# A change to a kernel

A Trainium2 kernel in raw Bass. Each change is traced through the code before it is run; then its result is given, and at the end why.

## The inputs

From the reference program:

~~~python
D_MODEL = 2048
BATCH = 1
SEQ = 512
DEPTH = 2
D_MIX = D_MODEL
BR = D_MIX // 4
CONV_A_WIDTH = 3
ATT_HEADS = 8
ATT_HEAD_DIM = BR // ATT_HEADS
DILATIONS = ((128, 1), (512, 4), (2048, 16))
BLK = 128
REL_BUCKETS = 32
REL_MAX_DIST = 2048
LRU_HEADS = 8
LRU_HEAD_DIM = BR // LRU_HEADS
CONV_C_WIDTH = 4
LRU_C = 8.0
S5_CH = 16
S5_GROUPS = BR // S5_CH
S5_STATE = 64
N_IN = 4 * BR + 4 * BR + 2 * BR + 2 * BR
ALPHA = (2 * DEPTH) ** 0.25
BETA = (8 * DEPTH) ** -0.25
LN_EPS = 1e-5
kernel_name = "hybrid_parallel_conv_dilattn_rglru_s5"
~~~

The reference program's inputs, by name, type and shape:

~~~text
x: float32 [1, 512, 2048]
c: float32 [1, 2048]
rel_bias: float32 [32, 8]
w_ada: float32 [2, 2048, 6144]
b_ada: float32 [2, 6144]
w_in: float32 [2, 2048, 6144]
conv_a: float32 [2, 3, 512]
conv_c: float32 [2, 4, 512]
conv_c_b: float32 [2, 512]
lru_wa: float32 [2, 8, 64, 64]
lru_ba: float32 [2, 512]
lru_wx: float32 [2, 8, 64, 64]
lru_bx: float32 [2, 512]
lru_lambda: float32 [2, 512]
s5_lam_re: float32 [2, 32, 64]
s5_lam_im: float32 [2, 32, 64]
s5_log_dt: float32 [2, 32]
s5_b_re: float32 [2, 32, 64, 16]
s5_b_im: float32 [2, 32, 64, 16]
s5_c_re: float32 [2, 32, 16, 64]
s5_c_im: float32 [2, 32, 16, 64]
s5_d: float32 [2, 512]
s5_w_glu: float32 [2, 512, 512]
s5_b_glu: float32 [2, 512]
w_out: float32 [2, 2048, 2048]
ln_g: float32 [2, 2048]
ln_b: float32 [2, 2048]
~~~

## The kernel

This version passes the check below. Parts that the changes do not touch are left out, as marked.

~~~python
import math
from contextlib import ExitStack
import numpy as np
import concourse.bass as bass
from concourse import mybir
F32 = mybir.dt.float32
F32R = mybir.dt.float32r
I32 = mybir.dt.int32
ALU = mybir.AluOpType
ACT = mybir.ActivationFunctionType
AX_X = mybir.AxisListType.X
P = 128
D = 2048
S = 512
DEPTH = 2
BR = D // 4
KT = D // P
CT = BR // P
ST = S // P
N_IN = 12 * BR
HEADS = 8
HD = BR // HEADS
CH = 16
NS = 64
SQ = 4
TC = P
ALPHA = (2 * DEPTH) ** 0.25
EPS = 1e-5
NEG = -1e30
ROUND = 12582912.0
TWO_PI = 6.2831845
LRU_C = 8.0
GELU_C = math.sqrt(2 / math.pi)
UNITS = ("d_u", "c_x", "q", "k", "v", "c_g", "d_g", "a_c", "a_x", "b_g", "a_g", "a_b")
COLUMN = dict(a_b=0, a_c=1, a_x=2, a_g=3, q=4, k=5, v=6, b_g=7, c_x=8, c_g=9, d_u=10, d_g=11)
HALF = 2 * len(UNITS)
KH = KT // 2
NRAW, NHL = 3, 2
W_OUT = 32
BY_TOKENS = 28
PAIRS_AT = [n for n in range(2, 26) for _ in range(2 if 9 <= n <= 12 or 21 <= n <= 24 else 1)]
OUT_K = (4, 5, 2, 3, 0, 1, 6, 7)
AHEAD_OF_GLU = 6
EARLY_K = [2 * kk + j for kk in OUT_K[:AHEAD_OF_GLU] for j in range(2)]
OP_PLACE = {2 * kk + j: 2 * i + j for i, kk in enumerate(OUT_K) for j in range(2)}
ADA_RING = 4
PRO_RING = 4
PRO_TILES = 2 * KT
EARLY = 4
EARLY_BANK = (5, 6, 0, 1)
EARLY_N = 2 * EARLY
DVE_LO = EARLY_N
KQ = KT // 4
EXTRA_RAW = [sum(n % NRAW == i for n in range(EARLY, EARLY_N)) for i in range(NRAW)]
# ... lines 55 to 65 stand in the diff
ROWS = {}
_n = 0
for _name, _rows in (("conv_a", 12), ("conv_c", 16), ("conv_c_b", 4), ("lru_ba", 4), ("lru_bx", 4),
                     ("lru_lambda", 4), ("s5_d", 4), ("s5_b_glu", 4), ("ln_g", 16), ("ln_b", 16),
                     ("s5_lam_re", 16), ("s5_lam_im", 16)):
    ROWS[_name] = (_n, _rows)
    _n += _rows
N_ROWS = _n
def bucket_of(d):
    if d < 16:
        return d
    return min(31, 16 + int(np.float32(math.log(d / 16) / math.log(128)) * np.float32(16)))
def half_unit(n, first=False):
    if first and n < EARLY:
        return n, 0
    return n // 2, n % 2
def pair_of(n):
    return PAIRS[n % 2], 2 + (n - EARLY) // 2
def unit_end(u, first=False):
    return EARLY + 2 + u // 2 if first and u < EARLY else 2 * u + 1
DRIVE = (((2, 0), (3, 0)), ((4, 1), (7, 0)), ((2, 1), (3, 1)), ((4, 2), (7, 2)))
class Signal:
    def __init__(self, sem, per=0, first=0):
        self.sem, self.per, self.first, self.local = sem, per, first, 0
    def at(self, n, step=0):
        return step * self.per + (self.first + n)
class Line:
    def __init__(self, eng):
        self.eng, self.step, self.last = eng, 0, None
    def __call__(self, ins, sig, n=1):
        ins.then_inc(sig.sem, n)
        sig.local += n
        self.last = sig
        return ins
    def settle(self):
        self.eng.wait_ge(self.last.sem, self.last.at(self.last.local, self.step))
    def enter(self, step, *sigs):
        self.step = step
        for s in sigs:
            s.local = 0
def trunk(nc, A, out):
# ... lines 107 to 109 left out
    with ExitStack() as ctx:
# ... lines 111 to 114 left out
        with ExitStack() as opening_only:
            opening_only.enter_context(nc.sbuf_tensor("op_hi_early", [P, KH, S], F32R))
            pro = opening_only.enter_context(nc.sbuf_tensor("pro", [P, PRO_RING, D], F32))
# ... lines 118 to 127 left out
        ada_in = sb("ada_in", [P, ADA_RING, S])
        ada_acc = sb("ada_acc", [P, 3, S])
        work = sb("work", [P, 20, S])
        with ExitStack() as loop_only:
            def early(name, shape):
                return loop_only.enter_context(nc.sbuf_tensor(name, shape, F32))
            late = early("late", [P, 4, S])
            bias_t = early("bias_t", [P, 2, S])
# ... lines 136 to 166 left out
        u_d, xc, q_t, k_t, v_t = (work[:, i, :] for i in range(5))
        u_swap = work[:, 17, :]
        s5_s = [work[:, 5 + i, :] for i in range(5)]
        s5_cc = s5_s[3][:, 0:256].rearrange("p (i g s) -> p i g s", i=2, g=2)
        s5_raw = s5_s[4][:, 0:256].rearrange("p (i s) -> p i s", i=4)
        w_glu = work[:, 5:9, :]
        v_s = work[:, 10, :].rearrange("p (k d) -> p k d", k=ST)
        prob = work[:, 11:14, :].rearrange("p a b -> p (a b)")
        lru_s = [work[:, 11 + i, :] for i in range(3)]
        p_t = [(work[:, 14, :], work[:, 15, :]), (q_t, k_t)]
        gx = work[:, 16:18, :]
        gt = work[:, 18:20, :]
        silu_d = late[:, :, :]
        ax = xp[:, 3:3 + S]
        gel = s5_s[3]
        glu_w_hi, glu_w_lo = y_round[:, 4:8, :], y_round[:, 0:4, :]
        glu_y_hi, glu_y_lo = y_round[:, 8:12, :], w_lo_x[:, :, :].rearrange("p i (a t) -> p (i a) t", t=S)
        gate_b = work[:, 0:4, :]
        scale_acc = [ada_acc[:, 0, :], ada_acc[:, 1, :], ada_acc[:, 2, :], work[:, 12, :]]
        glu_t = work[:, 14:18, :]
        ln_prev = work[:, 4:12, :].rearrange("p (i a) b -> p i (a b)", i=2)
        ln_last = [v.rearrange("p a b -> p (a b)") for v in (work[:, 14:18, :], ada_in[:, :, :])]
        scaled_pieces = [(t, D // 2 * i, D // 2 * (i + 1)) for t in range(2) for i in range(2)]
        whole_pieces = [(2, 0, D)] + [(3, S * i, S * (i + 1)) for i in range(4)]
        out_hi = [w_hi[:, 0, :], w_hi[:, 1, :], w_hi_x[:, 0, :], w_hi_x[:, 1, :]]
        out_lo = [w_lo[:, 0, :], w_lo[:, 1, :], w_lo_x[:, 0, :], w_lo_x[:, 1, :]]
        def before(n):
            return BY_TOKENS if n == W_OUT - 1 else n + 1 - NHL
        def slot_of(n):
            return {29: 2, 30: 3}.get(n, n % NHL)
        mix = work[:, 13, :]
        scale_sums = work[:, 18, :]
        x_turned = {KH + i: work[:, at, :] for i, at in enumerate((5, 6, 10, 11, 12, 13, 14, 15))}
        hf = work[:, 16:18, :]
        brow = ada_acc[0:HEADS, :, :].rearrange("p a b -> p (a b)")[:, 0:1280].rearrange("p (a b) -> p a b", a=2)
        rows = [late[:, 2 * l, P * l:P * l + 2 * P].rearrange("p (a b) -> p a b", a=2) for l in range(DEPTH)]
        mask_row = late[0:32, 1, P:2 * P]
        dt_row = late[0:16, 1, 2 * P:4 * P]
# ... lines 205 to 214 stand in the diff
        prob_of = [[prob[:, at:at + P * (t + 1)] for t, at in enumerate(P_AT)],
                   [ada_acc[:, 2, 0:P], prob[:, 1280:1536], ada_acc[:, 2, P:S], v_t]]
        TURNS = ((0,), (1, 3), (2,))
        TURN_AT = {0: 0, 1: 0, 3: 3 * P, 2: 0}
        bank = [ctx.enter_context(nc.psum_tensor(f"bank{i}", [P, S], F32)) for i in range(8)]
        const_done = signal("const_done")
        setup_dma = signal("setup_dma")
        row_dma = signal("row_dma")
        turned = signal("turned")
        setup_own = signal("setup_own")
        bias_own = signal("bias_own")
        param_own = signal("param_own")
        setup_dve = signal("setup_dve")
        setup_act = signal("setup_act")
        bias_row = signal("bias_row")
        bias_io = signal("bias_io")
        x_io = signal("x_io")
        out_dma = signal("out_dma")
        pro_in = [signal(f"pro_in{i}") for i in range(PRO_RING)]
        pro_used = signal("pro_used")
        sums_out = signal("sums_out")
        scaled = signal("scaled")
        sum_dma = signal("sum_dma")
        first_lo_done = signal("first_lo_done")
        sums_turned = signal("sums_turned")
        x_kept = signal("x_kept")
        class Layer:
            pass
        layers = []
        in_both = {}
        def both_layers(name, each):
            if name not in in_both:
                in_both[name] = signal(name)
            return Signal(in_both[name].sem, 0, each * len(layers))
        for l in range(DEPTH):
            s, n = Layer(), f"_{l}"
            s.raw_in = [signal(f"raw_in{i}" + n, HALF // NRAW * 16, 0 if l else 16 * EXTRA_RAW[i]) for i in range(NRAW)]
            s.hi_done = signal("hi_done" + n, HALF)
# ... lines 253 to 281 left out
            s.ada_in = [signal(f"ada_in{i}" + n, s.ada // ADA_RING * 16) for i in range(ADA_RING)]
# ... lines 283 to 313 left out
        def state_tiles(ct):
            y_0, y_1 = (y_t[:, bass.ds(ct + 4 * b, 1), :].rearrange("p o t -> p (o t)") for b in (0, 1))
            return [(y_0, y_1), (work[:, 15, :], s5_s[3]), (s5_s[4], k_t), (work[:, 16, :], work[:, 18, :])]
# ... lines 317 to 321 left out
        def _(sp):
            sp.dma_start(c_row, A["c"].rearrange("b (t p) -> (b t) p", p=P)).then_inc(setup_dma.sem, 16)
            sp.dma_start(rel[:, :], A["rel_bias"].rearrange("b h -> h b"),
                         allow_slow_non_contiguous=True).then_inc(setup_dma.sem, 16)
            def raw_load(l, step, n):
                s, (u, half) = layers[l], half_unit(n, l == 0 and step == 0)
                at = step * P + COLUMN[UNITS[u]] * BR
                sp.wait_ge(s.raw_used.sem, s.raw_used.at(n + 1 - NRAW, step))
                if l == 0 and step == 0 and EARLY <= n < EARLY_N:
                    units, quarter = pair_of(n)
                    for i in range(2):
                        at = COLUMN[UNITS[units[i]]] * BR
                        sp.dma_start(raw[:, n % NRAW, S * i:S * (i + 1)].rearrange("p (k n) -> p k n", k=KQ),
                                     w_in_v[0, :, KQ * quarter:KQ * (quarter + 1), at:at + P]).then_inc(s.raw_in[n % NRAW].sem, 16)
                    return
                sp.dma_start(raw[:, n % NRAW, :].rearrange("p (k n) -> p k n", k=KH),
                             w_in_v[l, :, half * KH:(half + 1) * KH, at:at + P])\
                    .then_inc(s.raw_in[n % NRAW].sem, 16)
            def s5_loads(l, step):
                s = layers[l]
                if step:
                    sp.wait_ge(s.c_done.sem, s.c_done.at(SQ, step - 1))
                for i, name in enumerate(("s5_b_re", "s5_b_im")):
                    src = A[name][l].rearrange("(s g) p c -> (g p) s c", g=2)
                    sp.dma_start(s5_raw[:, i, :].rearrange("p (s c) -> p s c", s=SQ),
                                 src[:, step * SQ:(step + 1) * SQ, :]).then_inc(s.s5_in.sem, 16)
                for i, name in enumerate(("s5_c_re", "s5_c_im")):
                    src = A[name][l].rearrange("g c p -> (g c) p")
                    sp.dma_start(s5_raw[:, 2 + i, :], src[step * P:(step + 1) * P, :]).then_inc(s.s5_in.sem, 16)
            RAW_AT = {9: 0, 15: 1, 18: 2, 22: 3, 26: 4, 29: 5, 31: 6}
            def x_load(a, b):
                w = slice(P * a, P * b)
                sp.dma_start(z[:, :, w], x_v[:, :, w]).then_inc(x_io.sem, 16)
            for a in range(PRO_TILES):
                if a == 6:
                    x_load(0, KH)
                if a == 17:
                    s5_loads(0, 0)
                if a in (22, 28):
                    x_load(KH + KQ * (a // 28), KH + KQ * (a // 28 + 1))
                if a in RAW_AT:
                    raw_load(0, 0, RAW_AT[a])
# ... lines 364 to 377 stand in the diff
                def lru_loads(step):
                    if step:
                        sp.wait_ge(s.full[6].sem, s.full[6].at(1, step - 1))
                    for i, name in enumerate(("lru_wa", "lru_wx")):
                        src = A[name][l].rearrange("h i j -> (h i) j")
                        for h in range(2):
                            at = step * P + 64 * h
                            sp.dma_start(lru_w[64 * h:64 * h + 64, i, 64 * h:64 * h + 64], src[at:at + 64, :])\
                                .then_inc(s.mix_in.sem, 16)
                def bias_loads(step):
                    if step:
                        sp.wait_ge(s.to_act.sem, s.to_act.at(2, step - 1))
                    elif l:
                        sp.wait_ge(layers[l - 1].mm_done.sem, layers[l - 1].mm_done.at(W_OUT, CT))
                    for h in range(2):
                        row = bias_rows_d[step * 2 + h, 0, 0:1]
                        src = bass.AP(tensor=bias_rows_d.tensor, offset=row.offset + P - 1,
                                      ap=[[640 - 8, P // 8], [640 - 1, 8], [1, S]])
                        sp.dma_start(bias_t[:, h, :], src).then_inc(s.mix_in.sem, 16)
                def ada_load(a, step, src):
                    sp.wait_ge(s.ada_used.sem, s.ada_used.at(a + 1 - ADA_RING, step))
                    sp.dma_start(ada_in[:, a % ADA_RING, :], src).then_inc(s.ada_in[a % ADA_RING].sem, 16)
                per_place = len(ADA_CHUNKS[l])
                def ada_loads(step, place):
                    for a in range(place * per_place, (place + 1) * per_place):
                        of, part = ADA_CHUNKS[l][a // KT]
# ... lines 404 to 420 stand in the diff
                        if step or n >= NRAW:
                            raw_load(l, step, n)
                        if l and step == 0 and n == NRAW - 1:
                            s5_loads(l, 0)
                            lru_loads(0)
                        if l and step == 0 and n == NRAW:
                            for t in range(2, ST):
                                sp.wait_ge(layers[l - 1].xn.sem, t + 1 + t // (ST - 1))
                                sp.dma_start(xn_v[:, t, :], z[:, t, :]).then_inc(x_io.sem, 16)
                        if l and step == 0 and n == NRAW + 1:
                            bias_loads(0)
                        if step < CT - 1:
                            if n == 12:
                                lru_loads(step + 1)
                            if n == 18:
                                bias_loads(step + 1)
                            if n == 22:
                                s5_loads(l, step + 1)
                        for place, at_half in enumerate(FIRST_ADA_AT):
                            if l == 0 and step == 1 and at_half == HALF + n:
                                ada_loads(0, place)
                        for place, at_half in enumerate(FIRST_ADA_AT if first else ADA_AT):
                            if (at_half if first else max(at_half, 2 - step)) == n:
                                ada_loads(step, place)
                def scale_pair(pair):
                    for a in (2 * pair, 2 * pair + 1):
                        at = 16 * P + S * (a // KT)
                        ada_load(a, CT, w_ada_v[l + 1, a % KT, :, at:at + S])
                for n in range(W_OUT):
                    chunk, kk = n // 8, OUT_K[n % 8]
                    sp.wait_ge(s.raw_used.sem, s.raw_used.at(n + 1 - NRAW, CT))
                    sp.dma_start(raw[:, n % NRAW, :].rearrange("p (k n) -> p k n", k=2),
                                 w_out_v[l, :, 2 * kk:2 * kk + 2, chunk * S:(chunk + 1) * S])\
                        .then_inc(s.raw_in[n % NRAW].sem, 16)
                    for pair in range(CT * KT // 2 if l < DEPTH - 1 else 0):
                        if n == (pair if pair < 2 else PAIRS_AT[pair - 2] + NRAW):
                            scale_pair(pair)
                    if n == NRAW - 1:
                        sp.wait_ge(s.step_end.sem, s.step_end.at(0, CT))
# ... lines 460 to 484 left out
                if l < DEPTH - 1:
                    sp.wait_ge(s.raw_used.sem, s.raw_used.at(W_OUT, CT))
                    for n in range(NRAW):
                        raw_load(l + 1, 0, n)
# ... lines 489 to 491 left out
                else:
                    for i, (t, a, b) in enumerate(whole_pieces):
# ... lines 494 to 498 left out
        def _(pool):
# ... lines 500 to 540 left out
            for l, s in enumerate(layers):
# ... lines 542 to 558 left out
            for i, (t, a, b) in enumerate(scaled_pieces):
# ... lines 560 to 562 left out
        def _(act):
# ... lines 564 to 596 left out
            for l, s in enumerate(layers):
# ... lines 598 to 609 left out
                def split_hi_first(n):
                    loads = n // NRAW + 1 + sum(m % NRAW == n % NRAW for m in range(EARLY, n + 1))
# ... lines 612 to 635 left out
                if l == 0:
# ... lines 637 to 640 left out
                    for n in range(NHL, EARLY):
# ... lines 642 to 644 left out
                    split_hi_first(EARLY)
# ... lines 646 to 648 left out
                    split_hi_first(EARLY + 1)
                    for k in range(KH + KQ, KT):
                        keep(k)
                    split_hi_first(EARLY + 2)
# ... lines 653 to 655 left out
                def act_step(ct, first=False, negate_from=0):
                    def unit(name):
                        u = UNITS.index(name)
                        act.wait_ge(s.mm_done.sem, s.mm_done.at(unit_end(u, first) + 1, ct))
                        return bank[EARLY_BANK[u] if first and u < EARLY else u % 2][:, :], s.free[u % 2]
# ... lines 661 to 707 left out
                    def after(name):
                        u = UNITS.index(name)
                        return EARLY_N - 1 + u // 2 if first and u < EARLY else unit_end(u) + 2
# ... lines 711 to 715 left out
                    for n in range(EARLY_N - 1 if first else 2, HALF):
# ... lines 717 to 742 left out
                        if n == EARLY_N + 2 and first:
# ... lines 744 to 746 left out
                        if n == 13:
                            act.wait_ge(s.full[7].sem, s.full[7].at(2, ct))
                            act.wait_ge(s.pv_done.sem, s.pv_done.at(0, ct))
                            act.activation(work[:, 10, :], bank[7][:, :], ACT.Copy).then_inc(s.free[7].sem, 1)
# ... lines 751 to 812 left out
                for t in range(ST):
                    if l < DEPTH - 1 and t == ST - 1:
                        first_hi(layers[l + 1], 0)
                        first_neg(layers[l + 1], 0)
                        first_hi(layers[l + 1], 1)
                        act.wait_ge(s.scale_sum.sem, 1)
                        act.activation(scale_sums, bank[0][:, :], ACT.Copy).then_inc(s.scale_kept.sem, 1)
                    act.wait_ge(s.var.sem, t + 1)
                    act.activation(mv[:, t, 2:3], mv[:, t, 1:2], ACT.Sqrt, bias=consts[:, 1:2], scale=1.0)\
                        .then_inc(s.std.sem, 1)
                    if l < DEPTH - 1 and t == ST - 1:
                        first_neg(layers[l + 1], 1)
                    for i, (of, a, b) in enumerate(scaled_pieces if l == DEPTH - 1 else ()):
                        if of == t:
                            act.wait_ge(s.xn.sem, i + 1)
                            act.activation(z[:, t, a:b], z[:, t, a:b], ACT.Copy, scale=mv[:, t, 3:4]).then_inc(scaled.sem, 1)
        @block.tensor
        def _(pe):
            def turn(out_, in_, sig):
                n = in_.shape[0]
                return pe.transpose(out_, in_, ident[0:n, 0:n]).then_inc(sig.sem, 1)
            pe.sem_inc(layers[0].mm_done.sem, NHL)
            pe.sem_inc(layers[0].hi_used.sem, NHL)
            pe.wait_ge(const_done.sem, 12)
            pe.wait_ge(setup_dma.sem, 32)
            turn(bank[3][:, 0:KT], c_row, turned)
            def turn_parameters():
                pe.wait_ge(row_dma.sem, 16 * 14 * DEPTH)
                for l in range(DEPTH):
                    turn(bank[0][:, N_ROWS * l:N_ROWS * (l + 1)], rows[l][0:N_ROWS, 0, :], turned)
                    turn(bank[1][:, 48 * l:48 * (l + 1)], rows[l][0:48, 1, :], turned)
                turn(bank[5][:, 0:32], mask_row[:, :], turned)
                pe.wait_ge(setup_own.sem, 1)
                for l in range(DEPTH):
                    turn(bank[4][:, 16 * l:16 * (l + 1)], dt_row[:, P * l:P * (l + 1)], turned)
            pe.wait_ge(setup_dve.sem, 2)
            def pro_tile(a):
                begin, end = max(b for b in (0, *PRO_ENDS) if b <= a), min(b for b in PRO_ENDS if b > a)
                loads = a // PRO_RING + 1 + max(0, (a - KT) // PRO_RING + 1)
                pe.wait_ge(pro_in[a % PRO_RING].sem, 16 * loads)
# ... lines 853 to 859 stand in the diff
                    pe.wait_ge(setup_dve.sem, 3)
                else:
                    pe.wait_ge(layers[0].hs.sem, part)
                pe.wait_ge(sums_out.sem, part + 1)
                for j in range(4):
                    mm = pe.transpose(bank[4][:, P * j:P * (j + 1)], cond_sums[:, part % 2, P * j:P * (j + 1)], ident[:, :])
                mm.then_inc(sums_turned.sem, 1)
            for a in range(KT):
                if a == 8:
                    turn_parameters()
                pro_tile(a)
            for l, s in enumerate(layers):
                def lo_ready(n, step):
                    slot = s.lo_in[n % NHL]
                    pe.wait_ge(slot.sem, slot.at(16 * (n // NHL + 1), step))
                def channel(k):
                    if l:
                        to = bank[3 + k % 4]
                        if k >= 4:
                            pe.wait_ge(s.op_hi.sem, k - 3)
                            if k % 2:
                                pe.wait_ge(s.hf_odd.sem, (k - 5) // 2 + 1)
                            else:
                                pe.wait_ge(s.hf_done.sem, (k - 4) // 2 + 1)
                    else:
                        half, i = k // KH, k % KH
                        to = bank[EARLY_TURN[half][i % len(EARLY_TURN[half])]]
                        pe.wait_ge(x_io.sem, 16 * (k // KQ if half else 1))
                        last = k - 3 if half == 0 else KH - 1
                        if half and i >= 2:
                            pe.wait_ge(x_kept.sem, i - 1)
                        elif last >= 0:
                            pe.wait_ge(s.op_hi.sem, last + 1)
                            if last % 2 or half:
                                pe.wait_ge(s.hf_odd.sem, (last + 1) // 2)
                            if last % 2 == 0 or half:
                                pe.wait_ge(s.hf_done.sem, last // 2 + 1)
                        if half == 0 and i == 2:
                            pe.wait_ge(s.hs.sem, 1)
# ... lines 899 to 901 left out
                def early_pass(n, tiles=()):
                    o = bank[EARLY_BANK[n]][:, :]
                    if n == 0:
                        ahead = [k for k in range(2) if EARLY_TURN[0][k] != 2]
                        for k in ahead:
                            channel(k)
                        turn_sums(0)
                        for k in range(len(ahead), 2):
                            channel(k)
                    pe.wait_ge(s.hi_done.sem, s.hi_done.at(n + 1))
                    for k in range(KH):
                        w = slice(P * k, P * (k + 1))
                        if n == 0:
                            pe.wait_ge(s.op_hi.sem, k + 1)
                        pe.matmul(o, w_hi[:, n % NHL, w], op_hi[k], start=k == 0, stop=False)
                        if n == 0:
                            if k == 0:
                                pe.wait_ge(first_lo_done.sem, n + 1)
                            if k + 2 < KH:
                                channel(k + 2)
                            pe.wait_ge(s.op_lo.sem, k + 1)
                        mm = pe.matmul(o, w_hi[:, n % NHL, w], op_lo[k], start=False, stop=False)
                        if k == KH - 1:
                            mm.then_inc(s.hi_used.sem, 1)
                        if n == 0:
                            mm = pe.matmul(o, w_lo[:, n % NHL, w], op_hi[k], start=False, stop=False)
                            if k == 0:
                                mm.then_inc(s.raw_used.sem, 1)
                            if k == KH - 1:
                                mm.then_inc(s.mm_done.sem, 1)
                        beside(n, k, tiles)
                    if n == 0:
                        return
                    pe.wait_ge(first_lo_done.sem, n + 1)
                    for k in range(KH):
                        w = slice(P * k, P * (k + 1))
                        mm = pe.matmul(o, w_lo[:, n % NHL, w], op_hi[k], start=False, stop=False)
                        if k == 0:
                            mm.then_inc(s.raw_used.sem, 1)
                    mm.then_inc(s.mm_done.sem, 1)
                def beside(n, j, tiles):
                    if j in tiles:
# ... lines 944 to 951 stand in the diff
                            for i, u in enumerate(units) for j in range(KQ)]
                def early_pair(n, tiles=()):
                    pe.wait_ge(s.hi_done.sem, s.hi_done.at(n + 1))
                    pe.wait_ge(s.op_hi.sem, KQ * (pair_of(n)[1] + 1))
                    pe.wait_ge(s.op_lo.sem, KQ * (pair_of(n)[1] + 1))
                    for j, (o, w, k) in enumerate(pair_blocks(n)):
                        pe.matmul(o, w_hi[:, n % NHL, w], op_hi[k], start=False, stop=False)
                        mm = pe.matmul(o, w_hi[:, n % NHL, w], op_lo[k], start=False, stop=False)
                        if j == 2 * KQ - 1:
                            mm.then_inc(s.hi_used.sem, 1)
                        beside(n, j, tiles)
                    pe.wait_ge(first_lo_done.sem, n + 1)
                    for j, (o, w, k) in enumerate(pair_blocks(n)):
# ... lines 965 to 972 stand in the diff
                    pe.wait_ge(s.hi_done.sem, s.hi_done.at(n + 1))
                    for j in range(KQ):
                        two = blocks[j], blocks[KQ + j]
                        pe.wait_ge(s.op_hi.sem, two[0][2] + 1)
                        for o, w, k in two:
                            pe.matmul(o, w_hi[:, n % NHL, w], op_hi[k], start=False, stop=False)
                        if j:
                            pe.wait_ge(s.op_lo.sem, two[0][2])
                            for o, w, k in (blocks[j - 1], blocks[KQ + j - 1]):
                                pe.matmul(o, w_hi[:, n % NHL, w], op_lo[k], start=False, stop=False)
                        else:
                            pe.wait_ge(first_lo_done.sem, n + 1)
                        if j < KQ - 1:
                            for i, (o, w, k) in enumerate(two):
                                mm = pe.matmul(o, w_lo[:, n % NHL, w], op_hi[k], start=False, stop=False)
                                if j == 0 and i == 0:
                                    mm.then_inc(s.raw_used.sem, 1)
                    (o_a, w_a, k), (o_b, w_b, _) = two
                    pe.matmul(o_a, w_lo[:, n % NHL, w_a], op_hi[k], start=False, stop=False)
                    pe.wait_ge(s.op_lo.sem, KT)
                    pe.matmul(o_a, w_hi[:, n % NHL, w_a], op_lo[k], start=False, stop=True)
                    pe.matmul(o_b, w_hi[:, n % NHL, w_b], op_lo[k], start=False, stop=False).then_inc(s.hi_used.sem, 1)
                    pe.matmul(o_b, w_lo[:, n % NHL, w_b], op_hi[k], start=False, stop=True).then_inc(s.mm_done.sem, 1)
                def first_unit():
                    pe.wait_ge(layers[l - 1].xn.sem, ST)
                    for k in range(4):
                        pe.transpose(bank[3 + k][:, P * (ST - 1):S], z[:, ST - 1, P * k:P * (k + 1)], ident[:, :])\
                            .then_inc(s.h_bank.sem, 1)
                    pe.wait_ge(layers[l - 1].xn.sem, ST + 1)
                    pe.wait_ge(s.hi_done.sem, s.hi_done.at(2))
                    for k in range(KT):
                        n, j = k // KH, k % KH
                        w = slice(P * j, P * (j + 1))
                        pe.wait_ge(s.op_hi.sem, k + 1)
                        pe.matmul(bank[0][:, :], w_hi[:, n, w], op_hi[k], start=k == 0, stop=False)
                        if j == 0:
                            pe.wait_ge(s.lo_in[n].sem, 16)
                        if k + 4 < KT:
# ... lines 1011 to 1020 left out
                def step(ct, begun=False):
# ... lines 1022 to 1035 left out
                    def s5_drive(q):
# ... lines 1037 to 1041 left out
                        for i, u in enumerate((u_d, u_swap)):
# ... lines 1043 to 1125 left out
                    put(EARLY_N - 2 if first else 3, s5_turn)
                    put(EARLY_N if first else 6, lru_gates)
                    for q, at in enumerate((EARLY_N - 1 if first else 5, EARLY_N - 1 if first else 5, 12, 12)):
                        put(at, s5_drive, q)
                    put(19, s5_outputs)
                    for t, at in enumerate((10, 10, 12, 13)):
                        put(at, scores, t)
                    put(11 if first else 10, v_turn)
                    for g, (at_turn, at_weigh) in enumerate(((16, 18), (18, 20), (20, 22))):
# ... lines 1135 to 1137 left out
                    if first:
                        for n in range(EARLY_N):
                            if n < EARLY:
                                early_pass(n, PRO_AT[n])
                            elif n == EARLY_N - 2:
                                newest_pair(n)
                            else:
                                early_pair(n, PRO_AT[n] if n < len(PRO_AT) else ())
# ... lines 1146 to 1149 left out
                    for n in range(EARLY_N if first else 2 if begun else 0, HALF):
# ... lines 1151 to 1173 left out
                pro_tiles = iter(range(KT, PRO_TILES))
# ... lines 1175 to 1269 left out
        def branch_loop(dve, l, s, line, own, tt, ts, stt, repeat, second_half=None):
            ADD, SUB, MUL = ALU.add, ALU.subtract, ALU.mult
            pr = {name: at for name, (at, _) in ROWS.items()}
            def dve_step(ct, first=False):
# ... lines 1274 to 1279 left out
                def ada(*counts):
                    n = FIRST_ADA[places[0]] if first else counts[l]
                    places[0] += 1
                    for _ in range(n):
# ... lines 1284 to 1286 left out
                        acc, src = ada_acc[:, chunk, :], ada_in[:, a % ADA_RING, :]
                        dve.wait_ge(s.ada_in[a % ADA_RING].sem, s.ada_in[a % ADA_RING].at(16 * (a // ADA_RING + 1), ct))
# ... lines 1289 to 1292 left out
                            ts(acc, src, cond[:, 0:1], MUL).then_inc(s.ada_used.sem, 1)
                def ada_read():
                    dve.wait_ge(s.full[5].sem, s.full[5].at(8, ct))
                    for i, (of, part) in enumerate(ADA_CHUNKS[l]):
                        to = bass.ds(ct * 4 + part, 4)
                        read = tt(ada_t[:, of, to], bank[5][:, 4 * i:4 * i + 4], ada_b[:, of, to], ADD)
                        if i == len(ADA_CHUNKS[l]) - 1:
                            read.then_inc(s.free[5].sem, 1)
                        else:
                            own(read, s.own)
                def col(name, k=0):
                    return par[:, l, bass.ds(ct + (pr[name] + k), 1)]
                def y_out(branch):
                    return y_t[:, bass.ds(ct + 4 * branch, 1), :].rearrange("p o t -> p (o t)")
                dve.wait_ge(s.s5_in.sem, s.s5_in.at(64, ct))
                own(dve.tensor_copy(s5_k[:, :, :], s5c[:, l, :, bass.ds(ct * SQ, SQ)]), s.own)
                for i in range(2):
                    for g in range(2):
                        c_in = s5_raw[:, 2 + i, :]
                        own(ts(s5_cc[:, i, g, :], c_in, mask[:, 2 * i + g:2 * i + g + 1], MUL), s.own)
                t1 = s5_s[2][:, 0:64].rearrange("p (s c) -> p s c", s=SQ)
                t2 = s5_s[2][:, 64:128].rearrange("p (s c) -> p s c", s=SQ)
                b_re, b_im = (s5_raw[:, i, :].rearrange("p (s c) -> p s c", s=SQ) for i in range(2))
                f_re, f_im = repeat(s5_k[:, 2, :], CH), repeat(s5_k[:, 3, :], CH)
                for i, (u_, v_, op) in enumerate(((b_re, b_im, SUB), (b_im, b_re, ADD))):
                    own(tt(t1, u_, f_re, MUL), s.own)
                    own(tt(t2, v_, f_im, MUL), s.own)
                    for g in range(2):
                        h = slice(64 * g, 64 * g + 64)
                        if i == 0:
                            own(tt(s5_bb[h, 0, :, g, :], t1[h], t2[h], op), s.own)
                        else:
                            own(tt(s5_bb[h, 1, 2:4, g, :], t1[h, 0:2, :], t2[h, 0:2, :], op), s.own)
                            own(tt(s5_bb[h, 1, 0:2, g, :], t1[h, 2:4, :], t2[h, 2:4, :], op), s.bb_done if g else s.own)
                turns = rot[:, 0, :, :]
                j_all = j_row[:, :].unsqueeze(1).to_broadcast([P, SQ, TC])
                own(tt(turns, repeat(s5_k[:, 1, :], TC), j_all, MUL), s.own)
                own(ts(rot[:, 1, :, :], turns, ROUND, ADD, ROUND, SUB), s.own)
                own(tt(turns, turns, rot[:, 1, :, :], SUB), s.own)
                own(stt(rot[:, 1, :, :], turns, -1.0, turns, MUL, ALU.max), s.to_act)
                if first:
                    second_half()
                ada(2, 1)
                ada(2, 1)
                ada(2, 1)
                if not first:
                    ada(2, 1)
                unit_copied(dve, s, "c_x", ct)
                own(ts(xc, xp[:, 3:3 + S], col("conv_c", 12), MUL, col("conv_c_b"), ADD), s.own)
                for k in (2, 1):
                    own(stt(xc, xp[:, k:k + S], col("conv_c", 4 * k), xc, MUL, ADD), s.own)
                own(stt(xc, xp[:, 0:S], col("conv_c"), xc, MUL, ADD), s.xc_done)
                ada(2, 1)
                w_re, w_im, t_ = (v.rearrange("p (a b) -> p a b", a=4) for v in s5_s[0:3])
                states = state_tiles(ct)
                def turns_of(q):
                    return (rot[:, i, q, :].unsqueeze(1).to_broadcast([P, 4, TC]) for i in (1, 0))
                def s5_in(q):
                    cos, sin = turns_of(q)
                    if q == 0:
                        dve.wait_ge(s.from_act.sem, s.from_act.at(1, ct))
                    banks = [b for b, _ in DRIVE[q]]
                    for b, use in DRIVE[q]:
                        dve.wait_ge(s.full[b].sem, s.full[b].at(use + 1, ct))
                    if q == 3:
                        s.free[7].local += 1
                    bu_re, bu_im = (bank[b][:, :].rearrange("p (a b) -> p a b", a=4) for b in banks)
                    own(tt(w_re, bu_re, cos, MUL), s.own)
                    own(tt(t_, bu_im, sin, MUL), s.own)
                    own(tt(w_re, w_re, t_, ADD), s.own)
                    own(tt(w_im, bu_im, cos, MUL), s.free[banks[1]])
                    own(tt(t_, bu_re, sin, MUL), s.free[banks[0]])
                    own(tt(w_im, w_im, t_, SUB), s.own)
                def s5_scan(q):
                    mag = s5_k[:, 0, q:q + 1].to_broadcast([P, TC])
                    cl, sl = rot[:, 1, q, TC - 1:TC], rot[:, 0, q, TC - 1:TC]
                    for c in range(S // TC):
                        i_re, i_im = (0.0, 0.0) if c == 0 else (carry[:, 1:2], carry[:, 3:4])
                        a, b = (v[:, c * TC:(c + 1) * TC] for v in s5_s[0:2])
                        own(dve.tensor_tensor_scan(a, mag, a, i_re, MUL, ADD), s.own)
                        own(dve.tensor_tensor_scan(b, mag, b, i_im, MUL, ADD), s.own)
                        if c < S // TC - 1:
                            e_re, e_im = a[:, TC - 1:TC], b[:, TC - 1:TC]
                            own(tt(carry[:, 0:1], e_im, sl, MUL), s.own)
# ... lines 1377 to 1388 left out
                def score_max(t):
                    for h in range(2):
# ... lines 1391 to 1397 left out
                        own(dve.tensor_tensor_reduce(prob_of[h][t], bank[b][:, at:at + w], bias_t[:, h, S - w:S], 1.0, -3e38,
# ... lines 1399 to 1488 left out
        def _(dve):
# ... lines 1490 to 1592 left out
            def conditioning(part):
                at = KH + KQ * (part - 1) if part else 0
                dve.wait_ge(pro_used.sem, PRO_ENDS[part])
# ... lines 1596 to 1612 left out
            for l, s in enumerate(layers):
# ... lines 1614 to 1631 left out
                def second_half():
                    first_lo(EARLY + 2)
# ... lines 1634 to 1637 left out
                    first_lo(EARLY + 3)
                if l == 0:
# ... lines 1640 to 1644 left out
                    for n in range(NHL, EARLY):
# ... lines 1646 to 1649 left out
                    for n in range(EARLY, EARLY + 2):
# ... lines 1651 to 1671 left out
                def scale_pair(pair):
                    for a in (2 * pair, 2 * pair + 1):
                        c, k, ring = a // KT, a % KT, s.ada_in[a % ADA_RING]
                        src = ada_in[:, a % ADA_RING, :]
# ... lines 1676 to 1817 left out
~~~

## The check

Each version is built for the chip and then run in the instruction-level simulator with its race detector on. The run must end, and the outputs must be finite and agree with the reference within bounds. A version can fail by a data race, a semaphore race, a deadlock, NaN or inf, wrong values, a read of memory that it has not written, or a refusal by the build. The simulator fills memory that was never written with NaN and refuses most reads of bytes that still belong to an earlier tile. The race detector takes semaphore waits and drains, with what follows from them, as order. Queue order serves between TensorE's matmuls and transposes, except in the row-tile case below; on another engine it does not order a compute instruction's write after an earlier compute instruction's read, whatever the distance. It also counts as data races, when nothing orders them, two engines on one PSUM bank and 32-partition quadrant, reads included; two matmuls from different row tiles of one tiling mode into one bank and quadrant; and two Pool instructions in which different Q7 cores both read or both write the same 16 partitions, the cores being counted from each operand's start partition. A wait on an engine's compute instruction covers its earlier compute instructions. Most reads of SBUF or PSUM bytes last written under another tensor's name are refused, padding included.

## Change 1, to the kernel above

~~~diff
--- before.py
+++ after.py
@@ -55,11 +55,12 @@
 PAIRS = ((0, 1), (2, 3))
 PRO_ENDS = (KT, KT + 8, KT + 16)
 TURNED_AT = {(2, 2): 8, (2, 4): 9, (2, 5): 10, (2, 7): 11, (4, 1): 12, (4, 3): 13, (4, 5): 14, (4, 7): 15}
-PRO_AT = ((1, 3, 6), (1, 3, 5), (0, 3, 7), (0, 5), (0, 5), (0, 3, 6))
+PRO_AT = ((0, 1, 3, 6), (2, 5), (0, 3, 7), (0, 3, 7), (2, 6), (0, 3))
+SUMS_AT = {(2, 6): 1, (5, 6): 2}
 EARLY_TURN = ((3, 7, 4), (3, 7))
 REPLICAS = 24
 ADA_CHUNKS = (((0, 32), (1, 0)), ((1, 32),))
-ADA_AT = (1, 2, 4, 5, 6, 7, 8, 10, 11, 13, 14, 17, 19, 22, 22, 23)
+ADA_AT = (1, 2, 4, 5, 6, 7, 8, 10, 12, 13, 14, 17, 19, 22, 22, 23)
 FIRST_ADA_AT = (0, 0, 9, 9, 10, 11, 12, 13, 15, 16, 21, 21, 23, 23, 24, 24)
 FIRST_ADA = (4, 0, 0, 2, 2, 2, 2, 2, 2, 0, 0, 4, 2, 2, 4, 4)
 OWN_STEPS = (169, 168)
@@ -205,10 +206,12 @@
         j_int = late[:, 2, 0:TC].bitcast(I32)
         tmp = late[:, 3, 0:2 * P].rearrange("p (a l b) -> p a l b", a=8, l=DEPTH)
         pro_ring = [pro[:, i, :] for i in range(PRO_RING)]
-        pro_last = [late[:, :, :].rearrange("p a b -> p (a b)"), pro_ring[1], pro_ring[2],
-                    ada_in[:, :, :].rearrange("p a b -> p (a b)")]
-        def pro_slot(a):
-            return (pro_last if a >= PRO_ENDS[1] else pro_ring)[a % PRO_RING]
+        pro_last = [[late[:, 2 * i:2 * i + 2, :].rearrange("p a b -> p (a b)") for i in range(2)], None, None,
+                    [bias_t[:, :, :].rearrange("p a b -> p (a b)"), work[:, 18:20, :].rearrange("p a b -> p (a b)")]]
+        def pro_half(a, i):
+            if a >= PRO_ENDS[1] and pro_last[a % PRO_RING]:
+                return pro_last[a % PRO_RING][i]
+            return pro_ring[a % PRO_RING][:, 2 * S * i:2 * S * (i + 1)]
         c_row, cond_rep = work[0:KT, 0, 0:P], work[:, 1, :].rearrange("p (k r) -> p k r", k=KT)
         cond_sums = work[:, 2:4, :]
         P_AT = [0, 128, 384, 768]
@@ -364,14 +367,14 @@
                 if a >= PRO_RING:
                     sp.wait_ge(pro_used.sem, a - PRO_RING + 1)
                 if a < KT:
-                    sp.dma_start(pro_slot(a).rearrange("p (i n) -> p i n", i=2),
+                    sp.dma_start(pro_ring[a % PRO_RING].rearrange("p (i n) -> p i n", i=2),
                                  w_ada_v[0, a, :, 0:2 * D].rearrange("p (i n) -> p i n", i=2)[:, :, 0:D // 2])\
                         .then_inc(pro_in[a % PRO_RING].sem, 16)
                 else:
                     quarter, k = a // 8, 2 * (a % 8)
                     w = slice(quarter * D // 4, (quarter + 1) * D // 4)
                     for i in range(2):
-                        sp.dma_start(pro_slot(a)[:, 2 * S * i:2 * S * (i + 1)].rearrange("p (i n) -> p i n", i=2),
+                        sp.dma_start(pro_half(a, i).rearrange("p (i n) -> p i n", i=2),
                                      w_ada_v[0, k + i, :, 0:2 * D].rearrange("p (i n) -> p i n", i=2)[:, :, w])\
                             .then_inc(pro_in[a % PRO_RING].sem, 16)
             for l, s in enumerate(layers):
@@ -404,17 +407,17 @@
                         ada_load(a, step, w_ada_v[of, a % KT, :, step * S + part * P:(step + 1) * S + part * P])
                 if l == 0:
                     raw_load(0, 0, EARLY_N - 1)
+                    for place, at_half in enumerate(FIRST_ADA_AT):
+                        if at_half == 0:
+                            ada_loads(0, place)
+                    raw_load(0, 0, EARLY_N)
                     sp.wait_ge(bias_row.sem, 1)
                     sp.dma_start(bias_rows_d, brow[:, 0, :].unsqueeze(1).to_broadcast([HEADS, REPLICAS, 640]))\
                         .then_inc(bias_io.sem, 16)
                     lru_loads(0)
-                    raw_load(0, 0, EARLY_N)
                     sp.wait_ge(bias_io.sem, 16)
+                    sp.wait_ge(pro_used.sem, PRO_TILES)
                     bias_loads(0)
-                    sp.wait_ge(pro_used.sem, PRO_TILES)
-                    for place, at_half in enumerate(FIRST_ADA_AT):
-                        if at_half == 0:
-                            ada_loads(0, place)
                 for step in range(CT):
                     first = l == 0 and step == 0
                     for n in range(EARLY_N + 1 if first else 0, HALF):
@@ -853,7 +856,7 @@
                 for g in range(4):
                     k = a if a < KT else 2 * (a % 8) + g // 2
                     mm = pe.matmul(bank[2][32 * g:32 * g + 32, :], cond_rep[:, k, :],
-                                   pro_slot(a)[:, S * g:S * (g + 1)], start=a == begin, stop=a == end - 1)
+                                   pro_half(a, g // 2)[:, S * (g % 2):S * (g % 2 + 1)], start=a == begin, stop=a == end - 1)
                 mm.then_inc(pro_used.sem, 1)
             def turn_sums(part):
                 if part == 0:
@@ -944,8 +947,8 @@
                         pro_tile(next(pro_tiles))
                     if (n, j) in TURNED_AT:
                         channel(TURNED_AT[n, j])
-                    if (n, j) == (2, 6):
-                        turn_sums(1)
+                    if (n, j) in SUMS_AT:
+                        turn_sums(SUMS_AT[n, j])
                 def pair_blocks(n):
                     units, quarter = pair_of(n)
                     return [(bank[EARLY_BANK[u]][:, :], slice(P * (KQ * i + j), P * (KQ * i + j + 1)), KQ * quarter + j)
@@ -965,8 +968,6 @@
                         mm = pe.matmul(o, w_lo[:, n % NHL, w], op_hi[k], start=False, stop=k == KT - 1)
                         if j == 0:
                             mm.then_inc(s.raw_used.sem, 1)
-                        if n == EARLY + 1 and j == 4:
-                            turn_sums(2)
                     mm.then_inc(s.mm_done.sem, 1)
                 def newest_pair(n):
                     blocks = pair_blocks(n)
~~~

### Trace

1. Hunks in order.
- H1: `PRO_AT` changes. `SUMS_AT` is new. `ADA_AT` place 9 goes from 11 to 12.
- H2: `pro_last` and `pro_half` replace `pro_slot`. Tiles 24 and up with a%4==3 move from `ada_in` to `bias_t` plus `work[:, 18:20]`. a%4==0 stays in `late`.
- H3: the prologue loads use `pro_half`.
- H4: on SP, the first `ada_loads` and `raw_load(0, 0, EARLY_N)` move ahead of the `bias_row` wait and the `bias_rows_d` store. The `pro_used` wait moves ahead of `bias_loads(0)`.
- H5: PE reads `pro_half`.
- H6 and H7: `turn_sums(2)` moves from the lo loop of pass 5, j==4, to `beside` at (5, 6).

2. H1, tile count. The new tuples hold 4+2+3+3+2+2 = 16, which equals PRO_TILES-KT = 32-16. Pass 0 runs tiles 16 to 19, pass 1 runs 20 and 21, pass 2 runs 22 to 24, pass 3 runs 25 to 27, pass 4 runs 28 and 29, and pass 5 runs 30 and 31. Every pass from 0 to 5 calls `beside` with j up to 7, so the iterator drains exactly.

3. Is a sum turned before its group ends, or is bank 2 restarted too soon? Group 1 ends at tile 23, placed at (2, 3). `turn_sums(1)` sits at (2, 6), and tile 24 (start=True on bank 2) at (2, 7). Between them PE executes `pe.wait_ge(sums_out.sem, part + 1)`, so bank 2 has been read out. Tile 16 likewise comes after `turn_sums(0)` in pass 0, which runs before the k loop. Group 2 ends at tile 31, (5, 3), before (5, 6).

4. Can `turn_sums(2)` at (5, 6) deadlock? It now precedes pass 5's `hi_used` and `raw_used` increments. `conditioning(2)` waits `pro_used` for 32, met at (5, 3). Tile 31's load waits `pro_used` 28, met in pass 4 (tile 28 makes it 29). `raw_load(0, 0, 6)`, issued before tile 31, waits `raw_used` 4, given in pass 3. `second_half` starts with `first_lo(EARLY + 2)`, whose raw slot, hi slot 0 and lo slot 0 need pass 4 only. `first_lo(7)` would need pass 5, and lines 1634 to 1637 stand between the two calls, which fits `conditioning(2)` there; those lines are left out. No printed line closes a cycle.

5. H2, shapes. A half is D//2 = 1024 floats. `late[:, 2i:2i+2]`, `bias_t[:, :, :]` and `work[:, 18:20]` are each 2·512 = 1024. The load views it as i=2 of 512, and PE takes S·(g%2) within half g//2, so g = 0..3 covers 0, 512, 0, 512 of the right halves. For slots 1 and 2 the list entry is None and the ring slice is used; a list of two views is truthy. All are plain fp32 SBUF operands.

6. Are `bias_t` and `work[:, 18:20]` free? Tile 27 loads after `pro_used` 24. Its writer and its reader use the same tensor names. The next write to `bias_t` is `bias_loads(0)`, now behind `sp.wait_ge(pro_used.sem, PRO_TILES)`, so tile 31 has been read. In `work`, `gt` and state tile 3 are printed users, and their first-step work comes behind later PE passes. Any opening writer of these rows in the left-out lines cannot be checked. `work` already carries `cond_rep`, `cond_sums` and `x_turned` while `pro` is live, and `late` and `bias_t` are allocated after `work`, so overlap with `pro` is not suggested.

7. H4, `ada_in`. Tiles no longer live there, so does dropping the wait for PRO_TILES matter to it? The loads are a = 0..3 (places 0 and 1, two each), with arguments to `s.ada_used.at` at or below 0. SP has already waited `pro_used` 28 for tile 31. The old code wrote tile 27 into `ada_in` at `pro_used` 24, so the bytes were free earlier still. The loads themselves are sound.

8. H4, what else did the old position order? Old SP sequence: wait `bias_row`, store `brow` to `bias_rows_d` with `.then_inc(bias_io.sem, 16)`, `sp.wait_ge(bias_io.sem, 16)`, and only then `ada_loads`. The source of that store is `brow = ada_acc[0:HEADS, ...][:, 0:1280]`, and `brow[:, 0, :]` covers floats 0 to 639, which is chunk 0 of `ada_acc` and 128 floats of chunk 1, on partitions 0 to 7.

9. The writer of those bytes is DVE's `ada`: `acc = ada_acc[:, chunk, :]`, then `ts(acc, src, cond[:, 0:1], MUL)` after waiting `s.ada_in[a % ADA_RING]` for 16. In the old code that wait implied the store had finished reading `brow`, since SP issued the load only after `bias_io` 16. Now the ada loads are issued before the store is even issued, so `ada_in` at 16 says nothing about it.

10. Does another line restore the order? The first `ada(2, 1)` call (FIRST_ADA[0] = 4) follows `second_half()`. `first_lo(6)` and `first_lo(7)` depend on raw loads 6 and 7, both issued before the store. `s5_in` 64 comes from loads at a = 17. SP reaches the store only after `raw_load(0, 0, 8)` waits `raw_used` 6, in the lo part of pass 5; `first_lo(7)` needs lo slot 1 back from pass 5. Both start around the same point, and the Trainium skill states that DMA data is known to have landed only at the full semaphore count. Nothing on that path waits for this DMA. The only printed wait on `bias_io` is SP's. A DVE wait could hide in lines 1274 to 1279, 1284 to 1286 or 1634 to 1637; those are left out.

11. H4, the rest. `raw_load(0, 0, 8)` waits `raw_used` 6, which does not depend on `bias_loads` or `lru_loads`. The step loop starts at n = 9, so load 8 is issued once. H1 place 9 at n = 12 comes after `lru_loads(step + 1)`, which waits `full[6]`. The gates need `xc_done`, before which DVE has used only places 0 to 3, so no cycle is seen.

12. Weighing. Tile layout, counts, bank 2 and the moved `turn_sums(2)` hold on the printed lines. The weak place is `ada_acc`: a DMA read of `brow` and DVE's first multiply into chunk 0, formerly ordered through `bias_io` and the ada load, now unordered on every printed path. The race detector goes by order, so it would be expected to report this whatever the timing. Only an unseen explicit wait would save it. The forecast is a data race.

Verdict before the run: it fails with a data race (chance of passing: 30 in 100).

### Result

The version failed with a data race.

~~~text
RaceCondition: Single-core race (core 0)
WRITE(ada_acc) without proper synchronization with prior op READ(ada_acc) that updates bias_io to 16, but this WRITE only waited on bias_io >= 0. The prior op is SDMA packets on HWDGE queue of SP (qSPDynamicHW) engines 0,1,2,3,4,5,6,7 (#74 on engine 0).
Prior Instruction I-168 :  SP DMACopy wait:S[bias_row]>=1 out=[dt.float32@bias_rows_scratch_set:[[640, 192], [1, 1], [1, 640]]] in=[dt.float32@ada_acc_set:[[1536, 8], [0, 24], [1, 640]]] queue=qSPDynamicHW mode=Copy oob_is_err=True cce_op=AluOpType.bypass single_packet=False ant_dge_precooked=False  update:S[bias_io]+=16
Current Instruction I-9417 : DVE TensorScalarPtr wait:S[ada_in0_0]>=16 out=[dt.float32@ada_acc_set:[[1536, 128], [1, 512]]] in=[dt.float32@ada_in_set:[[2048, 128], [1, 512]], dt.float32@cond_set:[[16, 128], [1, 1]]] op0=AluOpType.mult reverse0=False op1=AluOpType.bypass reverse1=False apply_transpose=False is_tensor_scalar_addr=False is_scalar_tensor_tensor=False is_tensor_tensor_scan=False negate_second_output=False  update:S[ada_used_0]++1
~~~

## Trying a fix

Steps 8 to 10 found this fault: `SP DMACopy` I-168 reads `brow` out of `ada_acc` and raises `bias_io` to 16, while `DVE TensorScalarPtr` I-9417 overwrites chunk 0 after waiting only for `ada_in0_0` at 16. DVE must itself wait for `bias_io` before its first `ada`, which keeps the early loads.

~~~diff
--- before.py
+++ after.py
@@ -1334,4 +1334,5 @@
                 if first:
                     second_half()
+                    dve.wait_ge(bias_io.sem, 16)
                 ada(2, 1)
                 ada(2, 1)
~~~

The full count of 16 shows that the store has read `brow`, and DVE now waits for it before any `ada` multiply. The store needs `raw_used` 6, from pass 5, and that pass needs `conditioning(2)`, likely inside `second_half()`, which stays ahead of the wait, so no cycle appears. No `own` count moves. What remains is a later fault that the race hid, perhaps in `work[:, 18:20]` or at place 9. Chance of passing: 85 in 100.

The patched version passed the check.

The run confirms that DVE's wait closes the race and adds no deadlock in the simulator; the patched version was not run on a chip. It cures the fault and keeps the early loads; DVE's first multiplies, and what DVE issues behind them, now wait for the store. No run tested a hunk alone. The forecast's "at place 9" is false: counted from 0, the changed entry is place 8. Its "likely inside `second_half()`" guesses at left-out lines.

## Why change 1 failed

The deciding rule comes from the Trainium skill's page "DMA: Bandwidth & Descriptors": only the full completion count means that a DMA's data has landed, and DMAs on one queue do not complete in order. Before the change, `sp.wait_ge(bias_io.sem, 16)` stood ahead of the ada loads; now they are issued before the store, so their count tells nothing of its read. On a chip, products could thus be stored in place of bias values; whether the timing would hit is not run.

The trace in hindsight. The trace's forecast was right. Steps 8 to 10 decided it: the lost `bias_io` order, the overlap of `brow` with chunk 0, and no wait on DVE.

Step 4 is false in "`pro_used` 28, met in pass 4": tile 27, the last of pass 3, makes it 28. Steps 1 and 11 are false in "place 9": `enumerate` counts from 0, and the entry changed from 11 to 12 is place 8. Step 1 is also too broad in "the prologue loads use `pro_half`": the loads of tiles 0 to 15 use `pro_ring`. None of these touches the finding.

Step 3's "so bank 2 has been read out" rested on left-out `conditioning` lines, step 4 on left-out `second_half` lines and step 6 on unseen writers. The first result settles step 10's doubt about a hidden DVE wait. The patched version passes with the new tile placement, so the other doubts did not show as faults in the simulator.

To carry over. When DMA issues are reordered, list every buffer that the old wait protected indirectly: a consumer's wait on one load's semaphore orders another DMA's read if that load was issued after a wait for the other DMA's full count. Without such a wait, a later load's full count orders the read where the load has a later packet in every ring that the other DMA used, since within one ring a later packet's write comes after an earlier packet's read. A load issued ahead of the other DMA, as here, orders nothing. Look through views such as `brow` over `ada_acc` for the overlap.
